# A change to a kernel

A Trainium2 kernel in raw Bass. Each change is traced through the code before it is run; then its result is given, and at the end why.

## The inputs

From the reference program:

~~~python
D_MODEL = 1024
BATCH = 1
SEQ = 1024
DEPTH = 1
D_SSM = D_MODEL // 2
SSM_GROUP = 16
N_SSM_GROUPS = D_SSM // SSM_GROUP
SSM_STATE = 64
HEAD_DIM = 64
D_ATTN = D_MODEL - D_SSM
N_HEADS = D_ATTN // HEAD_DIM
N_KV_HEADS = 2
GQA = N_HEADS // N_KV_HEADS
D_KV = N_KV_HEADS * HEAD_DIM
D_IN = D_SSM + D_ATTN + 6 * D_KV + 3 * N_HEADS
CMP_BLOCK = 32
CMP_STRIDE = 16
SEL_BLOCK = 64
SEL_TOPK = 16
N_LOCAL_BLOCKS = 2
WINDOW = 512
Q_BLOCK = 128
N_BUCKETS = 32
MAX_DISTANCE = 128
N_GROUPS = 4
EXPERTS_PER_GROUP = 8
TOPK_EXPERT = 2
D_EXPERT = D_MODEL // 4
EPS = 1e-6
NEG = -1e30
BIG = 1e9
kernel_name = 'hymba_s5_nsa_hier_moe_block'
~~~

The reference program's inputs, by name, type and shape:

~~~text
x: float32 [1, 1024, 1024]
norm1_g: float32 [1, 1024]
norm2_g: float32 [1, 1024]
final_g: float32 [1024]
w_in: float32 [1, 1024, 1816]
w_out: float32 [1, 1024, 1024]
ssm_a_re: float32 [1, 32, 64]
ssm_a_im: float32 [1, 32, 64]
ssm_b_re: float32 [1, 32, 64, 16]
ssm_b_im: float32 [1, 32, 64, 16]
ssm_c_re: float32 [1, 32, 16, 64]
ssm_c_im: float32 [1, 32, 16, 64]
ssm_d: float32 [1, 32, 16]
ssm_log_dt: float32 [1, 32]
ssm_w_glu: float32 [1, 512, 1024]
cmp_pos: float32 [1, 2, 32, 64]
cmp_w1: float32 [1, 2, 32, 64, 64]
cmp_w2: float32 [1, 2, 64, 64]
rel_bias: float32 [32, 8]
router_g_w: float32 [1, 1024, 4]
router_g_b: float32 [1, 4]
router_e_w: float32 [1, 4, 1024, 8]
router_e_b: float32 [1, 4, 8]
exp_w_gate: float32 [1, 4, 8, 1024, 256]
exp_w_up: float32 [1, 4, 8, 1024, 256]
exp_w_down: float32 [1, 4, 8, 256, 1024]
~~~

## The kernel

This version passes the check below. Parts that the changes do not touch are left out, as marked.

~~~python
from contextlib import ExitStack
import numpy as np
import concourse.bass as bass
from concourse import mybir
F32 = mybir.dt.float32
BF16 = mybir.dt.bfloat16
I32 = mybir.dt.int32
U32 = mybir.dt.uint32
ALU = mybir.AluOpType
ACT = mybir.ActivationFunctionType
AX = mybir.AxisListType
P = 128
T = 1024
D = 1024
NT = T // P
# ... lines 16 to 21 left out
HEADS, KV, HD = 8, 2, 64
GQA = HEADS // KV
CMP_BLOCK, CMP_STRIDE, WINDOW = 32, 16, 512
NCMP = (T - CMP_BLOCK) // CMP_STRIDE + 1
# ... lines 26 to 32 left out
CMP_TM = NCMP + 8 * (NT - 1)
CMP_Y = CMP_TM + 7
def bucket_of(dist):
    half = BUCKETS // 2
# ... lines 37 to 50 left out
def constants():
# ... lines 52 to 57 left out
    mats = {
        "ident": np.eye(P),
# ... lines 60 to 68 left out
        "seen": (q[:, None] >= CMP_BLOCK - 1) * 1.0,
    }
    at, cols = {}, 0
    for name, a in mats.items():
        at[name] = (cols, a.shape[1])
# ... lines 74 to 76 left out
    def __init__(self, eng, sem, n=0):
        self.eng, self.sem, self.n = eng, sem, n
# ... lines 79 to 87 left out
def bc(ap, n, at):
    dims = [list(d) for d in ap.ap]
    dims.insert(at, [0, n])
    return bass.AP(tensor=ap.tensor, offset=ap.offset, ap=dims)
def stage_project(nc, d, m, psum, sem, sb):
    w_view = d["w_in"][0].rearrange("(p k) n -> p k n", k=KD)
# ... lines 94 to 110 left out
    gates_raw = m["gates"]
# ... lines 112 to 114 left out
    t_done, t_out = sem("t_done"), sem("t_out")
# ... lines 116 to 122 left out
    w_dmas = [HEADS, 1, HEADS + 1, 2]
    loads = [(512, 512), (1024, 512), (1536, 280), (0, 512)]
    steps = []
    for n in range(4):
        steps += [("f", 0, n * P, m["qt"][:, n, :])]
# ... lines 128 to 139 left out
    with nc.Block() as block:
        @block.sync
        def _(sp):
            for i in range(NT):
# ... lines 144 to 146 left out
                if i == 1:
                    for h in range(HEADS):
                        c0 = (h % GQA) * P + (h // GQA) * HD
                        sp.dma_start(wring[:, 0, :, c0:c0 + HD], w_view[:, :, loads[0][0] + h * HD:loads[0][0] + h * HD + HD]
# ... lines 151 to 157 left out
        def _(gp):
# ... lines 159 to 175 left out
            for gh in range(2):
                src = d["ssm_log_dt"][0, gh * GL:gh * GL + GL]
                gp.dma_start(s5["dt"][gh * 64:gh * 64 + 64, 0], bc(src, 64, 0)).then_inc(s5_in, 16)
        @block.scalar
        def _(act):
            act.wait_ge(consts_in, 32)
            for i in range(NT):
                act.wait_ge(x_in[i % 2], 16 * (i // 2 + 1))
                if i >= 2:
                    act.wait_ge(t_done, 2 * (i - 1))
# ... lines 186 to 191 left out
            for k, (kind, load, n, half, dst) in enumerate(jobs):
                bank = psum[4 + k % 4]
                if k == 8:
                    act.wait_ge(exp_in, 1)
                    nc.scalar.activation(s5["dt"][:], s5["dt"][:], ACT.Exp).then_inc(exp_out, 1)
                if k == 10:
                    act.wait_ge(exp_in, 2)
                    nc.scalar.activation(s5["e"][:], s5["z"][:, 0:1], ACT.Exp).then_inc(exp_out, 1)
# ... lines 200 to 203 left out
                if kind == "f" and len(dst.shape) == 3:
                    if load == 1 and half == 0:
                        act.wait_ge(keys_zero, 2)
                    for v in range(KV):
                        ins = nc.scalar.copy(dst[v * HD:v * HD + HD, v], bank[v * HD:v * HD + HD])
                elif kind == "f":
                    ins = nc.scalar.mul(dst, bank[:], HD ** -0.5 if load == 0 else 1.0)
                elif load == 1:
                    ins = nc.scalar.copy(m["vs"][:, n], bank[:, 0:P])
                elif load == 2:
                    nc.scalar.activation(m["gates"][:, n], bank[:, P:P + 24], ACT.Sigmoid)
                    ins = nc.scalar.copy(m["vw"][:, n], bank[:, 0:P])
                else:
                    ins = nc.scalar.copy(m["u"][:].rearrange("p g (j h) -> p j g h", j=STEPS)[:, n],
                                         bank[:].rearrange("p (g h) -> p g h", h=GH))
                ins.then_inc(mm_out, 1)
        @block.tensor
        def _(pe):
            pe.wait_ge(consts_in, 32)
            for i in range(NT):
                pe.wait_ge(xn_ready, i + 1)
                for half in range(2):
                    n = 2 * i + half
                    if n >= 4:
                        pe.wait_ge(t_out, n - 3)
                    for k in range(4):
                        src = xn[:, i % 2, :].rearrange("p (q k) -> p k q", k=KD)[:, 4 * half + k]
                        ins = nc.tensor.transpose(psum[n % 4][:, k * P:k * P + P], src, m["ident"])
                    ins.then_inc(t_done, 1)
            pe.wait_ge(s5_in, 16 * 16)
            pe.wait_ge(t_out, 16)
            for ri in range(2):
                for t in range(2):
                    nc.tensor.transpose(psum[0][:, (2 * ri + t) * P:(2 * ri + t + 1) * P], craw[:, ri, t], m["ident"])
            for ri in range(2):
                ins = nc.tensor.transpose(psum[1][:, ri * 16:ri * 16 + 16], araw[:, ri], m["ident"][0:16, 0:16])
            ins.then_inc(raw_t, 1)
            for k, (kind, load, n, half, dst) in enumerate(jobs):
                bank, slot = psum[4 + k % 4], wring[:, load % 2]
# ... lines 243 to 246 left out
                for c in range(KD):
                    flags = dict(start=c == 0, stop=c == KD - 1)
                    if kind == "f":
                        ins = nc.tensor.matmul(bank[:], slot[:, c, n:n + P], ht[:, c, half * 512:half * 512 + 512], **flags)
                    elif load == 3:
                        tok = ht[:, c, :].rearrange("p (c j) -> p j c", j=STEPS)[:, n]
                        ins = nc.tensor.matmul(bank[:], tok, slot[:, c, :], **flags)
                    else:
                        c0, w = (3 * P, P) if load == 1 else (P, P + 24)
                        ins = nc.tensor.matmul(bank[:, 0:w], ht[:, c, n * P:n * P + P], slot[:, c, c0:c0 + w], **flags)
                ins.then_inc(mm_done, 1)
        @block.vector
        def _(dve):
# ... lines 260 to 267 left out
            for i in range(NT):
                if i + 1 < NT:
                    normalise(i + 1)
                for half in range(2):
                    n = 2 * i + half
                    dve.wait_ge(t_done, n + 1)
                    V.tensor_tensor(ht[:, 4 * half:4 * half + 4, i * P:i * P + P],
                                    psum[n % 4][:].rearrange("p (k q) -> p k q", k=4),
                                    bc(g1[:, 4 * half:4 * half + 4], P, 2), ALU.mult).then_inc(t_out, 1)
            s5_parameters(nc, dve, chain, m, s5, bri, cri, tmp, psum, s5_in, raw_t, exp_in, exp_out)
def inverse_root(nc, chain, out, root, ss, t):
    V = nc.vector
    chain.note(V.tensor_scalar(t[:, 0:1], ss, 1.0 / D, EPS, ALU.mult, ALU.add))
    chain(V.reciprocal(out, root))
# ... lines 282 to 285 left out
def s5_parameters(nc, dve, chain, m, s5, bri, cri, tmp, psum, s5_in, raw_t, exp_in, exp_out):
    V = nc.vector
# ... lines 288 to 294 left out
    def cmul(o_re, o_im, a_re, a_im, b_re, b_im, t):
        tt(o_re, a_re, b_re, ALU.mult)
        tt(t, a_im, b_im, ALU.mult)
        tt(o_re, o_re, t, ALU.subtract)
# ... lines 299 to 314 left out
    ts(t[:, 6], t[:, 6], rounder, None, ALU.subtract)
# ... lines 316 to 330 left out
    chain(V.reciprocal(t[:, 0], t[:, 0]))
# ... lines 332 to 336 left out
    tt(t[:, 0], t[:, 0], em[:, 0], ALU.subtract)
# ... lines 338 to 348 left out
    chain(V.reciprocal(den[:, 0], den[:, 0]))
# ... lines 350 to 357 left out
    cmul(m["bbar"][:, 0], m["bbar"][:, 1], bri[:, 0], bri[:, 1], bc(w[:, 0], GH, 2), bc(w[:, 1], GH, 2), tb)
# ... lines 359 to 362 left out
    for k in (1, 2, 4):
        cmul(pw[:, 0, k + 1:2 * k + 1], pw[:, 1, k + 1:2 * k + 1], pw[:, 0, 1:k + 1], pw[:, 1, 1:k + 1],
             bc(pw[:, 0, k], k, 1), bc(pw[:, 1, k], k, 1), tmp[:, 0:k * GL].rearrange("p (k g) -> p k g", k=k))
# ... lines 366 to 368 left out
    def m1_product(out, p_part, b_part):
        for j in range(STEPS):
            chain.note(V.tensor_tensor(out[:, :, j], bc(pw[:, p_part, STEPS - 1 - j], GH, 2), m["bbar"][:, b_part], ALU.mult))
# ... lines 372 to 374 left out
    tt(o[:, 0], o[:, 0], t4, ALU.subtract)
# ... lines 376 to 379 left out
    def c_product(out, p_part, c_part):
        for k in range(STEPS + 1):
            chain.note(V.tensor_tensor(out[:, :, k], bc(pw[:, p_part, k], GH, 2), cri[:, c_part], ALU.mult))
# ... lines 383 to 386 left out
    tt(q[:, 0], q[:, 0], t5, ALU.subtract)
# ... lines 388 to 391 left out
def stage_s5(nc, d, m, psum, sem, sb):
    V = nc.vector
# ... lines 394 to 409 left out
    t_done, t_out = sem("s5_t_done"), sem("s5_t_out")
# ... lines 411 to 417 left out
    with nc.Block() as block:
# ... lines 419 to 431 left out
        def _(act):
            for n in range(16):
                act.wait_ge(t_done, n + 1)
                dst = (ut[:, 4 * n:4 * n + 4] if n < 8 else
                       m1[:, (n - 8) // 4, 4 * ((n - 8) % 4):4 * ((n - 8) % 4) + 4])
                nc.scalar.copy(dst, psum[n % 2][:].rearrange("p (g c) -> p g c", g=4)).then_inc(t_out, 1)
            for n in range(8):
                act.wait_ge(taps_done, n + 1)
                nc.scalar.copy(taps[0:GH, 4 * n:4 * n + 4], psum[n % 2][0:GH].rearrange("p (g c) -> p g c", g=4)
# ... lines 441 to 454 left out
        def _(pe):
            for n in range(16):
                if n >= 2:
                    pe.wait_ge(t_out, n - 1)
                for k in range(4):
                    src = (m["u"][:, 4 * n + k] if n < 8 else m["m1t"][:, (n - 8) // 4, 4 * ((n - 8) % 4) + k])
                    ins = nc.tensor.transpose(psum[n % 2][:, k * P:k * P + P], src, m["ident"])
                ins.then_inc(t_done, 1)
            pe.wait_ge(t_out, 16)
# ... lines 464 to 475 left out
            for n in range(8):
                if n >= 2:
                    pe.wait_ge(taps_out, n - 1)
                for k in range(4):
                    g = 4 * n + k
                    gh, gl = g // GL, g % GL
                    half = slice(gh * 64, gh * 64 + 64)
# ... lines 483 to 488 left out
            for n in range(8):
# ... lines 490 to 492 left out
                gh, half = n % 2, slice((n % 2) * 64, (n % 2) * 64 + 64)
# ... lines 494 to 501 left out
            for n in range(8):
                if n >= 4:
                    pe.wait_ge(yt_out, n - 3)
                for k in range(4):
                    ins = nc.tensor.transpose(psum[n % 4][:, k * P:k * P + P],
                                              y_sb[:, 4 * (n % 2) + k, (n // 2) * P:(n // 2) * P + P], m["ident"])
# ... lines 508 to 520 left out
        def _(dve):
# ... lines 522 to 524 left out
            def cmul(o_re, o_im, a_re, a_im, b_re, b_im, t):
                tt(o_re, a_re, b_re, ALU.mult)
                tt(t, a_im, b_im, ALU.mult)
                tt(o_re, o_re, t, ALU.subtract)
                tt(o_im, a_re, b_im, ALU.mult)
                tt(t, a_im, b_re, ALU.mult)
                tt(o_im, o_im, t, ALU.add)
            def square(z, a, b):
                tt(a, z[:, 0], z[:, 1], ALU.mult)
                tt(b, z[:, 1], z[:, 1], ALU.mult)
                tt(z[:, 0], z[:, 0], z[:, 0], ALU.mult)
                tt(z[:, 0], z[:, 0], b, ALU.subtract)
                chain(V.tensor_scalar(z[:, 1], a, 2.0, None, ALU.mult))
            for _ in range(3):
                square(m["unit"], rot[:, 0], rot[:, 1])
            tt(rho[:, 0], m["decay"][:, 0], m["decay"][:, 0], ALU.mult)
            tt(rho[:, 1], rho[:, 0], rho[:, 0], ALU.mult)
            tt(rho[:, 0], rho[:, 1], rho[:, 1], ALU.mult)
            chain(V.memset(turn[:, 0, :, 0:1], 1.0))
            chain(V.memset(turn[:, 1, :, 0:1], 0.0))
            n = 1
            while n < CHUNKS:
                cmul(turn[:, 0, :, n:2 * n], turn[:, 1, :, n:2 * n], turn[:, 0, :, 0:n], turn[:, 1, :, 0:n],
                     bc(m["unit"][:, 0], n, 2), bc(m["unit"][:, 1], n, 2),
                     tmp[:, 0:GL * n].rearrange("p (g c) -> p g c", g=GL))
                n *= 2
                if n < CHUNKS:
                    square(m["unit"], rot[:, 0], rot[:, 1])
            for n in range(8):
                dve.wait_ge(v_done, n + 1)
                v = psum[4 + n % 4][:].rearrange("p (g r c) -> p g r c", g=2, r=2)
                wn = w[:, 2 * n:2 * n + 2]
                t = tmp[:, 0:512].rearrange("p (g r c) -> p g r c", g=2, r=2)
                chain.note(V.tensor_tensor(wn, v, bc(turn[:, 0, 2 * n:2 * n + 2], 2, 2), ALU.mult))
                V.tensor_tensor(t, v, bc(turn[:, 1, 2 * n:2 * n + 2], 2, 2), ALU.mult).then_inc(v_used, 1)
                dve.wait_ge(v_used, n + 1)
                chain.sync()
                chain.note(V.tensor_tensor(wn[:, :, 0], wn[:, :, 0], t[:, :, 1], ALU.add))
                tt(wn[:, :, 1], wn[:, :, 1], t[:, :, 0], ALU.subtract)
            dve.wait_ge(taps_out, 8)
            dve.wait_ge(skip_in, 16)
            tt(dmul, bc(m["ident"][0:GH, 0:GH], GROUPS, 1), bc(skip[:], GH, 2), ALU.mult)
            V.tensor_tensor(taps[0:GH, :, 0:GH], taps[0:GH, :, 0:GH], dmul, ALU.add).then_inc(taps_ready, 1)
            for gl in range(GL):
                for ri in range(2):
                    chain.note(V.tensor_tensor_scan(w[:, gl, ri], bc(rho[:, 0, gl:gl + 1], CHUNKS, 1)[:, :, 0], w[:, gl, ri],
                                                    0.0, ALU.mult, ALU.add))
            chain.sync()
            dve.wait_ge(m3_in, 16 * STEPS)
            chain(V.memset(s[:, :, :, 0:1], 0.0))
            for n in range(4):
                g4 = slice(4 * n, 4 * n + 4)
                t = tmp[:].rearrange("p (g r c) -> p g r c", g=4, r=2)
                chain.note(V.tensor_tensor(t, w[:, g4], bc(turn[:, 1, g4], 2, 2), ALU.mult))
                chain.sync()
                tt(w[:, g4], w[:, g4], bc(turn[:, 0, g4], 2, 2), ALU.mult)
                chain.note(V.tensor_tensor(s[:, g4, 0, 1:], w[:, g4, 0, 0:-1], t[:, :, 1, 0:-1], ALU.subtract))
                chain.sync()
                V.tensor_tensor(s[:, g4, 1, 1:], w[:, g4, 1, 0:-1], t[:, :, 0, 0:-1], ALU.add).then_inc(turned, 1)
                dve.wait_ge(turned, n + 1)
            for n in range(8):
                dve.wait_ge(yt_done, n + 1)
                dst = yt[:, n // 2].rearrange("p (c i) -> p i c", i=STEPS)[:, 4 * (n % 2):4 * (n % 2) + 4]
                V.tensor_copy(dst, psum[n % 4][:].rearrange("p (i c) -> p i c", i=4)).then_inc(yt_out, 1)
            for n in range(8):
                dve.wait_ge(sig_done, n + 1)
                V.tensor_tensor(m["ys"][:, n // 2, (n % 2) * 512:(n % 2) * 512 + 512], psum[2 + n % 2][:],
                                tmp[:, (n % 2) * 512:(n % 2) * 512 + 512], ALU.mult).then_inc(glu_out, 1)
def stage_compress(nc, d, m, psum, sem, sb):
    V = nc.vector
    near_cols, cmp_cols = NEAR_W, CMP_STRIDE * CMP_Y
    rows_d = nc.dram_tensor("bias_rows", (HEADS, near_cols + cmp_cols), F32, kind="Internal").ap()
    tables_buf = sb("tables", [P, near_cols + cmp_cols])
    tables = tables_buf[0:BUCKETS + 1]
    tabx = sb("tabx", [BUCKETS + 1, HEADS])
    rows = sb("rows", [HEADS, near_cols + cmp_cols])
    ctm = sb("ctm", [P, HEADS, CMP_TM])
    w1 = m["x1"][:].rearrange("p a b -> p (a b)").rearrange("p (i l f) -> p i l f", i=2, l=CMP_BLOCK)
    w2 = sb("w2", [P, 2, P])
    posraw = sb("posraw", [2 * CMP_BLOCK, 2, HD])
    win = m["wout"][:].rearrange("p a b -> p (a b)")[:, 0:4096].rearrange("p (i l n) -> p i l n", i=2, l=CMP_BLOCK)
    flipped = m["wout"][:].rearrange("p a b -> p (a b)")[:, 4096:4096 + HEADS * NEAR].rearrange("p (h k) -> p h k", h=HEADS)
    hid_b = sb("hid_b", [P, 2])
# ... lines 608 to 617 stand in the diff
    kv_done, kv_out = sem("kv_done"), sem("kv_out")
    qk_done, s_taken, s_ready, e_done = sem("c_qk_done"), sem("c_s_taken"), sem("c_s_ready"), sem("c_e_done")
    t_done, t_out, pv_done, o_out = sem("c_t_done"), sem("c_t_out"), sem("c_pv_done"), sem("c_o_out")
    flip_done = sem("flip_done")
    chain_s, act_s = sem("cmp_chain"), sem("cmp_act_chain")
    pieces = [(0, near_cols)] + [(near_cols + k * cmp_cols // 4, cmp_cols // 4) for k in range(4)]
    with nc.Block() as block:
        @block.sync
        def _(sp):
# ... lines 627 to 643 stand in the diff
            gp.wait_ge(rows_stored, 16)
            width = near_cols + cmp_cols
            for a in range(NT):
                src = bass.AP(tensor=rows_d.tensor, offset=near_cols + 7 - a,
                              ap=[[CMP_Y, CMP_STRIDE], [width, HEADS], [1, CMP_TM]])
                gp.dma_start(ctm[a * CMP_STRIDE:(a + 1) * CMP_STRIDE], src).then_inc(ctm_in, 16)
            src = bass.AP(tensor=rows_d.tensor, offset=0, ap=[[1, P], [width, HEADS], [1, NEAR]])
            gp.dma_start(flipped, src).then_inc(near_in, 16)
        @block.scalar
        def _(act):
            for n in range(2):
                act.wait_ge(hid_done, n + 1)
                nc.scalar.copy(hid_b[:, n:n + 1], psum[6 + n][:, NCMP:NCMP + 1]).then_inc(act_s, 1)
                act.wait_ge(act_s, n + 1)
# ... lines 658 to 678 stand in the diff
            pe.wait_ge(chain_s, 1)
# ... lines 680 to 690 stand in the diff
                ins.then_inc(hid_done, 1)
            pe.wait_ge(hid_out, 2)
            pe.wait_ge(rows_out, 5)
            nc.tensor.matmul(psum[0][:, 0:NCMP], w2[:, 0], hid[:, 0, 0:NCMP], start=True, stop=True)
# ... lines 695 to 719 stand in the diff
                for h in range(HEADS):
                    v = h // GQA
# ... lines 722 to 729 stand in the diff
        @block.vector
        def _(dve):
            chain = Chain(dve, chain_s)
            chain.note(V.memset(tabx[BUCKETS:BUCKETS + 1], MASKED))
            for n, (c0, w) in enumerate(pieces):
                dve.wait_ge(rows_done, n + 1)
                V.tensor_copy(rows[:, c0:c0 + w], psum[n][0:HEADS, 0:w]).then_inc(rows_out, 1)
            dve.wait_ge(pos_t, 1)
            for i, name in enumerate(("kct", "vct")):
                for l in range(CMP_BLOCK):
                    chain.note(V.tensor_copy(win[:, i, l, 0:NCMP], m[name][:, l:l + CMP_STRIDE * (NCMP - 1) + 1:CMP_STRIDE]))
                chain(V.tensor_copy(win[:, i, :, NCMP], psum[5][:, i * CMP_BLOCK:(i + 1) * CMP_BLOCK]))
# ... lines 742 to 774 stand in the diff
def stage_attend(nc, d, m, psum, sem, sb):
    V = nc.vector
    prob = sb("prob", [P, 2, T])
    pt = sb("pt", [P, 2, T])
    nmax = sb("nmax", [P, 2])
    sums = sb("sums", [P, 2, NT, HEADS])
    coef = sb("coef_o", [P, 2, HEADS])
    tmp = sb("att_tmp", [P, 512])
    qk_done, max_done, e_done = sem("qk_done"), sem("max_done"), sem("e_done")
    t_done, t_out, pv_done, o_out = sem("t_done2"), [sem("t_out_act"), sem("t_out_dve")], sem("pv_done"), sem("o_out")
    o_ready, at_done, at_out = sem("o_ready"), sem("at_done"), sem("at_out")
    chain_s = sem("att_chain")
    items = [(c, i + GQA * v, br) for c in range(NT) for i in range(GQA) for v in range(KV) for br in range(2)]
    def blocks(k):
        c, _, br = items[k]
        return list(range(0 if br == 0 else max(0, c - WINDOW // P), c + 1))
    rounds = []
    first_round = []
    for k in range(len(items)):
        b = blocks(k)
        first_round.append(len(rounds))
        rounds += [(k, b[n:n + 4], n) for n in range(0, len(b), 4)]
    first_round.append(len(rounds))
    scores_at = [psum_pair(psum, 0), psum_pair(psum, 2)]
    with nc.Block() as block:
        @block.sync
        def _(sp):
            sp.dma_start(m["wout"][:], d["w_out"][0].rearrange("(k p) n -> p k n", p=P)).then_inc(m["wout_in"], 16)
            sp.dma_start(m["x1"][:], d["x"][0].rearrange("(i p) n -> p i n", p=P)).then_inc(m["x_in"], 16)
        @block.gpsimd
        def _(gp):
            gp.dma_start(m["g2"], d["norm2_g"][0].rearrange("(p k) -> p k", k=KD)).then_inc(m["r_in"], 16)
            gp.dma_start(m["rw"][:, :, 0:NG], d["router_g_w"][0].rearrange("(p k) n -> p k n", k=KD)).then_inc(m["r_in"], 16)
            for g in range(NG):
                gp.dma_start(m["rw"][:, :, NG + g * EPG:NG + g * EPG + EPG],
                             d["router_e_w"][0, g].rearrange("(p k) n -> p k n", k=KD)).then_inc(m["r_in"], 16)
            gp.dma_start(m["rb"][:, 0:NG], bc(d["router_g_b"][0], P, 0)).then_inc(m["r_in"], 16)
            gp.dma_start(m["rb"][:, NG:], bc(d["router_e_b"][0].rearrange("g e -> (g e)"), P, 0)).then_inc(m["r_in"], 16)
        def evict(eng, copy, r):
            k, b, n0 = rounds[r]
            if k >= 2:
                eng.wait_ge(pv_done, k - 1)
            eng.wait_ge(t_done, r + 1)
            copy(pt[:, k % 2, n0 * P:(n0 + len(b)) * P], psum[4 + r % 2][:, 0:len(b) * P]).then_inc(t_out[r % 2], 1)
        @block.scalar
        def _(act):
            for k, (c, h, br) in enumerate(items):
                act.wait_ge(max_done, k + 1)
                if k >= 2:
                    act.wait_ge(t_done, first_round[k - 1])
                n = len(blocks(k)) * P
                nc.scalar.activation(prob[:, k % 2, 0:n], scores_at[k % 2][:, 0:n], ACT.Exp, bias=nmax[:, k % 2:k % 2 + 1],
                                     accum_out=sums[:, br, c, h:h + 1]).then_inc(e_done, 1)
                for r in range(first_round[k], first_round[k + 1]):
                    if r % 2 == 0:
                        evict(act, nc.scalar.copy, r)
        @block.tensor
        def _(pe):
            def scores(k):
                c, h, br = items[k]
                keys = (m["ksz"] if br == 0 else m["kwz"])[:, h // GQA]
                if k >= 2:
                    pe.wait_ge(e_done, k - 1)
                b = blocks(k)
                for n in range(0, len(b), 4):
                    w = min(4, len(b) - n) * P
                    k0 = b[n] * P
                    ins = nc.tensor.matmul(scores_at[k % 2][:, n * P:n * P + w], m["qt"][:, h % GQA, c * P:c * P + P],
                                           keys[:, k0:k0 + w], start=True, stop=True)
                ins.then_inc(qk_done, 1)
            def transposes(k):
                pe.wait_ge(e_done, k + 1)
                for r in range(first_round[k], first_round[k + 1]):
                    if r >= 2:
                        pe.wait_ge(t_out[r % 2], (r - 2) // 2 + 1)
                    _, b, n0 = rounds[r]
                    for n in range(len(b)):
                        ins = nc.tensor.transpose(psum[4 + r % 2][:, n * P:n * P + P],
                                                  prob[:, k % 2, (n0 + n) * P:(n0 + n + 1) * P], m["ident"])
                    ins.then_inc(t_done, 1)
            def outputs(k):
                c, h, br = items[k]
                vals = m["vs"] if br == 0 else m["vw"]
                last = first_round[k + 1] - 1
                for r in range(max(first_round[k], last - 1), last + 1):
                    pe.wait_ge(t_out[r % 2], r // 2 + 1)
                if h == 0 and c >= 1:
                    pe.wait_ge(o_out, 2 * c)
                b = blocks(k)
                for n, kb in enumerate(b):
                    ins = nc.tensor.matmul(psum[6 + br][:, h * HD:h * HD + HD], pt[:, k % 2, n * P:n * P + P],
                                           vals[:, kb, (h // GQA) * HD:(h // GQA) * HD + HD], start=n == 0, stop=n == len(b) - 1)
                ins.then_inc(pv_done, 1)
            scores(0)
            for k in range(len(items)):
                if k + 1 < len(items):
                    scores(k + 1)
                transposes(k)
                if k >= 1:
                    outputs(k - 1)
            outputs(len(items) - 1)
            for c in range(NT):
                pe.wait_ge(o_ready, c + 1)
                if c < 2:
                    pe.wait_ge(t_out[0], (len(rounds) + 1) // 2)
                    pe.wait_ge(t_out[1], len(rounds) // 2)
                else:
                    pe.wait_ge(at_out, c - 1)
                for n in range(4):
                    ins = nc.tensor.transpose(psum[4 + c % 2][:, n * P:n * P + P], m["oacc"][:, c, n * P:n * P + P], m["ident"])
                ins.then_inc(at_done, 1)
        @block.vector
        def _(dve):
            chain = Chain(dve, chain_s)
            def biased(k):
# ... lines 890 to 897 left out
                if k >= 2:
                    dve.wait_ge(e_done, k - 1)
                V.tensor_reduce(nmax[:, k % 2:k % 2 + 1], s[:, 0:n], axis=AX.X, op=ALU.max, negate=True).then_inc(max_done, 1)
            biased(0)
            for k, (c, h, br) in enumerate(items):
# ... lines 903 to 908 left out
                if ended and ended[1:] == (HEADS - 1, 1):
                    mix(nc, dve, chain, m, psum, ended[0], k, pv_done, sums, coef, tmp, o_out, o_ready)
            mix(nc, dve, chain, m, psum, NT - 1, len(items), pv_done, sums, coef, tmp, o_out, o_ready)
            for c in range(NT):
                dve.wait_ge(at_done, c + 1)
                V.tensor_copy(m["at"][:, :, c * P:c * P + P], psum[4 + c % 2][:].rearrange("p (b q) -> p b q", b=4)
                              ).then_inc(at_out, 1)
# ... lines 916 to 918 left out
def mix(nc, dve, chain, m, psum, c, products, pv_done, sums, coef, tmp, o_out, o_ready):
    V = nc.vector
    heads = "p (h e) -> p h e"
    dve.wait_ge(pv_done, products)
    chain(V.reciprocal(coef[:], sums[:, :, c]))
    gates = m["gates"][:, c].rearrange("p (h b) -> p b h", b=3)
    chain(V.tensor_tensor(coef[:], coef[:], gates[:, 1:3], ALU.mult))
    for br in range(2):
        V.tensor_tensor(tmp[:].rearrange(heads, h=HEADS), psum[6 + br].rearrange(heads, h=HEADS),
                        bc(coef[:, br], HD, 2), ALU.mult).then_inc(o_out, 1)
        dve.wait_ge(o_out, 2 * c + br + 1)
        ins = V.tensor_tensor(m["oacc"][:, c], m["oacc"][:, c], tmp[:], ALU.add)
# ... lines 931 to 935 left out
def stage_out(nc, d, m, psum, sem, sb):
    V = nc.vector
# ... lines 938 to 946 left out
    t_done, t_out, l_done, l_out = sem("t2_done"), sem("t2_out"), sem("l_done"), sem("l_out")
    chain_s = sem("out_chain")
    xn_rows = m["xn_rows"].rearrange("(i p) n -> i p n", p=P)
    with nc.Block() as block:
# ... lines 951 to 973 left out
        def _(pe):
# ... lines 975 to 983 left out
            def transposes(i):
                pe.wait_ge(xn_ready, i + 1)
                for half in range(2):
                    n = 2 * i + half
                    if n >= 2:
                        pe.wait_ge(t_out, n - 1)
                    for k in range(4):
                        src = xn[:, i % 2, :].rearrange("p (q k) -> p k q", k=KD)[:, 4 * half + k]
                        ins = nc.tensor.transpose(psum[4 + half][:, k * P:k * P + P], src, m["ident"])
                    ins.then_inc(t_done, 1)
            def route(i):
                pe.wait_ge(t_out, 2 * i + 2)
# ... lines 996 to 1013 left out
        def _(dve):
# ... lines 1015 to 1027 left out
            for i in range(NT):
                dve.wait_ge(root_done, i + 1)
                inverse_root(nc, chain, rstd[:, i:i + 1], root[:, i:i + 1], ss[:, i:i + 1], newton)
                if i >= 2:
                    dve.wait_ge(stored[i % 2], 16 * (i // 2))
                    dve.wait_ge(t_done, 2 * (i - 1))
# ... lines 1034 to 1040 left out
                for half in range(2):
                    n = 2 * i + half
                    dve.wait_ge(t_done, n + 1)
                    V.tensor_tensor(h2t[:, i % 2, 4 * half:4 * half + 4], psum[4 + half].rearrange("p (k q) -> p k q", k=4),
                                    bc(m["g2"][:, 4 * half:4 * half + 4], P, 2), ALU.mult).then_inc(t_out, 1)
# ... lines 1046 to 1049 left out
def stage_route(nc, d, m, psum, sem, sb):
    V = nc.vector
# ... lines 1052 to 1078 left out
    with nc.Block() as block:
        @block.scalar
        def _(act):
            act.wait_ge(exp_in, 1)
            nc.scalar.activation(gt[:], gt[:], ACT.Exp).then_inc(exp_out, 1)
            nc.scalar.activation(s1["x"][:], s1["x"][:], ACT.Exp).then_inc(exp_out, 1)
# ... lines 1085 to 1088 left out
            nc.tensor.matmul(psum[0][:, 0:NT * E], m["before"], sel[:].rearrange(flat), start=True, stop=False)
# ... lines 1090 to 1098 left out
        def _(dve):
# ... lines 1100 to 1104 left out
            def reduce(o, a, op):
                chain(V.tensor_reduce(o, a, axis=AX.X, op=op))
            def top(o, l, t, n, best):
                reduce(best, l, ALU.max)
                tt(t, l, bc(best, n, 2), ALU.is_equal)
                tt(t, t, bc(m["first8"][:, 0:n], NT, 1), ALU.mult)
                reduce(s1["ms"][:], t, ALU.max)
                tt(o, t, bc(s1["ms"][:], n, 2), ALU.is_equal)
# ... lines 1113 to 1115 left out
            tt(lw[:], lx, bc(gsel[:], EPG, 3), ALU.mult)
# ... lines 1117 to 1121 left out
            tt(gt[:], lg, bc(s1["gmax"][:], NG, 2), ALU.subtract)
            tt(s1["x"][:], s1["l2"][:], s1["l1"][:], ALU.subtract)
            dve.sem_inc(exp_in, 1)
            for k in range(2):
                tt(pick[:, k].rearrange("p i (g e) -> p i g e", g=NG), bc(gsel[:], EPG, 3), bc(oh[:, k], NG, 2), ALU.mult)
# ... lines 1127 to 1135 left out
            chain(V.reciprocal(m["coef"][:, :, 0], s1["inv"][:]))
# ... lines 1137 to 1140 left out
            tt(over[:], bc(cnt[:], 7, 2), bc(m["over"][:, 0:7], E, 1), ALU.is_gt)
            reduce(nov[:], over[:], ALU.add)
            chain(V.tensor_tensor_scan(ovend[:], m["ones"][:, 0:E], nov[:], 0.0, ALU.mult, ALU.add))
            tt(ovbase[:], ovend[:], nov[:], ALU.subtract)
            ts(ovbase[:], ovbase[:], float(E - 1), ALU.add)
            for name, src in (("pos", None), ("eid", m["row"][:, 0:E]), ("base", ovbase[:])):
                for k in range(2):
                    tt(prod[:], pick[:, k], pos[:] if src is None else bc(src, NT, 1), ALU.mult)
# ... lines 1149 to 1151 left out
            tt(cm[:], bc(c["pos"], 7, 2), bc(m["over"][:, 0:7], 2 * NT, 1), ALU.is_ge)
# ... lines 1153 to 1156 left out
            tt(c["base"], c["base"], c["eid"], ALU.subtract)
# ... lines 1158 to 1162 left out
            tt(tile_hot[:], bc(c["eid"], tiles, 2), bc(m["row"][:, 0:tiles], 2 * NT, 1), ALU.is_equal)
            tt(tile_hot[:], tile_hot[:], bc(c["val"], tiles, 2), ALU.mult)
            for k in range(2):
                tt(row_hot[:, k * NT:k * NT + NT], bc(ch["pos"][:, k], P, 2), bc(m["row"], NT, 1), ALU.is_equal)
                dve.sem_inc(hot_ready, 1)
            tt(ovt[:], bc(ovend[:], 16, 1), bc(m["row"][:, 0:16], E, 2), ALU.is_le)
# ... lines 1169 to 1177 left out
def load_gate_up(nc, d, m, eng, e, b):
    for k, name in enumerate(("exp_w_gate", "exp_w_up")):
        src = d[name][0].rearrange("g e (p k) f -> (g e) p k f", k=KD)[bass.ds(e, 1)]
        eng.dma_start(m["wgu"][:, b, :, k * DE:k * DE + DE], src.rearrange("a p k f -> p (a k) f")).then_inc(m["w_in"][b], 16)
def load_down(nc, d, m, eng, e, b):
    src = d["exp_w_down"][0].rearrange("g e (p k) n -> (g e) p k n", k=2)[bass.ds(e, 1)]
    eng.dma_start(m["wd"][:, b], src.rearrange("a p k f -> p (a k) f")).then_inc(m["w_in"][b], 16)
# ... lines 1185 to 1187 left out
def stage_experts(nc, d, m, psum, sem, sb):
    V = nc.vector
# ... lines 1190 to 1198 left out
    s = {n: sem("e_" + n) for n in "x_t x_out gu act hid h_t h_out y_done y_act y_dve idx zeroed let_go".split()}
    w_in = m["w_in"]
# ... lines 1201 to 1217 left out
    def pe_x(pe, n, b, wait):
        for half in range(2):
            if wait:
                pe.wait_ge(s["x_out"], 2 * n - 1 + half)
            for k in range(4):
                src = xg[:, b, :].rearrange("p (q k) -> p k q", k=KD)[:, 4 * half + k]
                ins = nc.tensor.transpose(psum[half][:, k * P:k * P + P], src, m["ident"])
# ... lines 1225 to 1230 left out
    def pe_down(pe, n, b, p, wait):
        pe.wait_ge(s["hid"], n + 1)
        for k in range(2):
            ins = nc.tensor.transpose(psum[4 + p][:, k * P:k * P + P],
                                      hid[:, p, :].rearrange("p (q k) -> p k q", k=2)[:, k], m["ident"])
# ... lines 1236 to 1240 left out
        for half in range(2):
# ... lines 1242 to 1245 left out
    def act_tile(act, n, p, wait):
# ... lines 1247 to 1249 left out
        nc.scalar.copy(hidt[:, p].rearrange("p k q -> p (k q)"), psum[4 + p][:, 0:2 * P]).then_inc(s["h_out"], 1)
# ... lines 1251 to 1253 left out
        nc.scalar.copy(y[:, p, 0:512], psum[6]).then_inc(s["y_act"], 1)
    def dve_x(dve, n, p):
        for half in range(2):
            dve.wait_ge(s["x_t"], 2 * n + 1 + half)
            V.tensor_tensor(xt[:, p, 4 * half:4 * half + 4], psum[half].rearrange("p (k q) -> p k q", k=4),
                            bc(m["g2"][:, 4 * half:4 * half + 4], P, 2), ALU.mult).then_inc(s["x_out"], 1)
# ... lines 1260 to 1282 left out
    with nc.Block() as block:
# ... lines 1284 to 1297 left out
        def _(gp):
# ... lines 1299 to 1302 left out
            nc.gpsimd.memset(xg[:], 0.0).then_inc(s["zeroed"], 1)
            gp.wait_ge(s["zeroed"], 1)
# ... lines 1305 to 1326 left out
        def _(pe):
            pe.wait_ge(x_in[0], 16)
            pe_x(pe, 0, 0, False)
            def body(i, n, u, last):
                pe.wait_ge(w_in[u], 48 * (i + 1))
# ... lines 1332 to 1338 left out
            def over(k):
                pe.wait_ge(x_in[0], 16 * k + 16 * (groups + 1))
                pe_x(pe, k + E, 0, True)
                pe.wait_ge(w_in[0], 48 * k + 48 * (groups + 1))
# ... lines 1343 to 1367 left out
def stage_final(nc, d, m, psum, sem, sb, out):
    V = nc.vector
# ... lines 1370 to 1383 left out
    with nc.Block() as block:
        @block.sync
        def _(sp):
            sp.dma_start(fg[:], bc(d["final_g"], P, 0)).then_inc(fg_in, 16)
# ... lines 1388 to 1424 left out
def build(nc, d, out, tap=None, upto=99):
    with ExitStack() as ctx:
        banks = ctx.enter_context(nc.psum_tensor("banks", [P, 8 * 512], F32))
        psum = [banks[:, i * 512:(i + 1) * 512] for i in range(8)]
        def sem(name):
            return ctx.enter_context(nc.semaphore(name))
# ... lines 1431 to 1438 left out
        consts, at, _ = constants()
# ... lines 1440 to 1452 left out
        m["w_in"] = [sem(f"e_w{n}") for n in range(UN)]
        with ExitStack() as most:
# ... lines 1455 to 1461 left out
            m["qt"] = part("p (b t) -> p b t", 4 * T, b=4)
            m["at"] = m["qt"]
            for name in ("kct", "vct"):
                m[name] = part("p t -> p t", T)
            for name in ("ksz", "kwz"):
                m[name] = part("p (v t) -> p v t", KV * T, v=KV)
# ... lines 1468 to 1473 left out
            m["near"] = part("p (h k) -> p h k", HEADS * NEAR, h=HEADS)
            m["oacc"] = part("p (i n) -> p i n", NT * 512, i=NT)
            m["wgu"] = shared[:, 0:before].rearrange("p (b k n) -> p b k n", b=UN, k=KD)
            m["wd"] = shared[:, before:].rearrange("p (b k n) -> p b k n", b=UN, k=2)
            with ExitStack() as attn:
                m["gates"] = allocator(attn)("gates", [P, NT, 3 * HEADS])
# ... lines 1480 to 1504 left out
INPUTS = ['x', 'norm1_g', 'norm2_g', 'final_g', 'w_in', 'w_out', 'ssm_a_re', 'ssm_a_im', 'ssm_b_re', 'ssm_b_im',
          'ssm_c_re', 'ssm_c_im', 'ssm_d', 'ssm_log_dt', 'ssm_w_glu', 'cmp_pos', 'cmp_w1', 'cmp_w2', 'rel_bias',
# ... lines 1507 to 1520 left out
~~~

## The check

Each version is built for the chip and then run in the instruction-level simulator with its race detector on. The run must end, and the outputs must be finite and agree with the reference within bounds. A version can fail by a data race, a semaphore race, a deadlock, NaN or inf, wrong values, a read of memory that it has not written, or a refusal by the build. The simulator fills memory that was never written with NaN and refuses most reads of bytes that still belong to an earlier tile.

## Change 1, to the kernel above

~~~diff
--- before.py
+++ after.py
@@ -608,10 +608,11 @@
     hid = sb("hid", [P, 2, 64])
     kc = sb("kc", [P, KV, 64])
     vc = sb("vc", [64, P])
-    sc = sb("sc", [P, 2, HEADS, NCMP])
+    sc = sb("sc", [P, 3, HEADS, NCMP])
     pt = tables_buf[0:64, 0:2 * HEADS * P].rearrange("p (s h q) -> p s h q", s=2, h=HEADS)
-    stat = sb("cmp_stat", [P, 2, 3, HEADS])
-    tab_in, w_in, zeroed = sem("tab_in"), sem("cmp_w_in"), sem("cmp_zeroed")
+    stat = sb("cmp_stat", [P, 3, 4, HEADS])
+    tab_in, pos_in, zeroed = sem("tab_in"), sem("cmp_pos_in"), sem("cmp_zeroed")
+    w_in = [sem("cmp_wk_in"), sem("cmp_wv_in")]
     rows_done, rows_out, rows_stored, ctm_in, near_in = (sem(x) for x in ("rows_done", "rows_out", "rows_stored", "ctm_in", "near_in"))
     pos_t, pos_out = sem("pos_t"), sem("pos_out")
     win_ready, hid_done, hid_out = sem("win_ready"), sem("hid_done"), sem("hid_out")
@@ -627,17 +628,20 @@
             sp.dma_start(tables, d["tables"]).then_inc(tab_in, 16)
             sp.dma_start(tabx[0:BUCKETS], d["rel_bias"]).then_inc(tab_in, 16)
             for v in range(KV):
-                sp.dma_start(posraw[:, v], d["cmp_pos"][0].rearrange("i l e -> (i l) e")).then_inc(w_in, 16)
-            sp.wait_ge(zeroed, 3)
+                sp.dma_start(posraw[:, v], d["cmp_pos"][0].rearrange("i l e -> (i l) e")).then_inc(pos_in, 16)
             for i in range(2):
                 for v in range(KV):
                     half = slice(v * HD, v * HD + HD)
-                    sp.dma_start(w1[half, i, :, half], d["cmp_w1"][0, i].rearrange("l e f -> e l f")).then_inc(w_in, 16)
-                    sp.dma_start(w2[half, i, half], d["cmp_w2"][0, i]).then_inc(w_in, 16)
+                    sp.dma_start(w1[half, i, :, half], d["cmp_w1"][0, i].rearrange("l e f -> e l f")).then_inc(w_in[i], 16)
+                    sp.dma_start(w2[half, i, half], d["cmp_w2"][0, i]).then_inc(w_in[i], 16)
         @block.gpsimd
         def _(gp):
-            nc.gpsimd.memset(w1, 0.0).then_inc(zeroed, 1)
-            nc.gpsimd.memset(w2[:], 0.0).then_inc(zeroed, 1)
+            for i in range(2):
+                for v in range(KV):
+                    half, other = slice(v * HD, v * HD + HD), slice(HD - v * HD, P - v * HD)
+                    nc.gpsimd.memset(w1[half, i, :, other], 0.0).then_inc(zeroed, 1)
+                    nc.gpsimd.memset(w2[half, i, other], 0.0).then_inc(zeroed, 1)
+            gp.wait_ge(zeroed, 8)
             nc.gpsimd.memset(kc[:], 0.0).then_inc(zeroed, 1)
             gp.wait_ge(rows_out, 5)
             gp.dma_start(rows_d, rows[:]).then_inc(rows_stored, 16)
@@ -658,21 +662,23 @@
                 nc.scalar.activation(hid[:, n, 0:NCMP], psum[6 + n][:, 0:NCMP], ACT.Gelu_apprx_tanh,
                                      bias=hid_b[:, n:n + 1]).then_inc(hid_out, 1)
             act.wait_ge(kv_done, 1)
-            act.wait_ge(zeroed, 3)
+            act.wait_ge(zeroed, 9)
             for v in range(KV):
                 nc.scalar.copy(kc[v * HD:v * HD + HD, v, 0:NCMP], psum[0][v * HD:v * HD + HD, 0:NCMP]).then_inc(kv_out, 1)
             nc.scalar.copy(vc[0:NCMP], psum[1][0:NCMP, 0:P]).then_inc(kv_out, 1)
-            for c in range(NT + 1):
-                if c < NT:
-                    act.wait_ge(s_ready, c + 1)
-                    nc.scalar.activation(sc[:, c % 2], sc[:, c % 2], ACT.Exp).then_inc(e_done, 1)
-                if c > 0:
-                    for k in range(2):
-                        act.wait_ge(t_done, 2 * (c - 1) + k + 1)
-                        if c - 1 >= 2:
-                            act.wait_ge(pv_done, c - 2)
-                        nc.scalar.copy(pt[0:NCMP, (c - 1) % 2, 4 * k:4 * k + 4],
-                                       psum[4 + k][0:NCMP].rearrange("p (h q) -> p h q", h=4)).then_inc(t_out, 1)
+            def exps(c):
+                act.wait_ge(s_ready, c + 1)
+                nc.scalar.activation(sc[:, c % 3], sc[:, c % 3], ACT.Exp).then_inc(e_done, 1)
+            exps(0)
+            for c in range(NT):
+                if c + 1 < NT:
+                    exps(c + 1)
+                for k in range(2):
+                    act.wait_ge(t_done, 2 * c + k + 1)
+                    if c >= 2:
+                        act.wait_ge(pv_done, c - 1)
+                    nc.scalar.copy(pt[0:NCMP, c % 2, 4 * k:4 * k + 4],
+                                   psum[4 + k][0:NCMP].rearrange("p (h q) -> p h q", h=4)).then_inc(t_out, 1)
         @block.tensor
         def _(pe):
             pe.wait_ge(tab_in, 32)
@@ -680,11 +686,13 @@
             for n, (c0, w) in enumerate(pieces):
                 ins = nc.tensor.matmul(psum[n][0:HEADS, 0:w], tabx[:], tables[:, c0:c0 + w], start=True, stop=True)
                 ins.then_inc(rows_done, 1)
-            pe.wait_ge(w_in, 16 * 10)
+            pe.wait_ge(pos_in, 16 * KV)
             nc.tensor.transpose(psum[5][:, 0:2 * CMP_BLOCK], posraw[:].rearrange("p v e -> p (v e)"),
                                 m["ident"][0:2 * CMP_BLOCK, 0:2 * CMP_BLOCK]).then_inc(pos_t, 1)
             for i in range(2):
                 pe.wait_ge(win_ready, i + 1)
+                pe.wait_ge(w_in[i], 16 * 2 * KV)
+                pe.wait_ge(zeroed, 4 * (i + 1))
                 for l in range(CMP_BLOCK):
                     ins = nc.tensor.matmul(psum[6 + i][:, 0:NCMP + 1], w1[:, i, l], win[:, i, l],
                                            start=l == 0, stop=l == CMP_BLOCK - 1)
@@ -695,25 +703,13 @@
             nc.tensor.matmul(psum[1][0:NCMP, 0:P], hid[:, 1, 0:NCMP], w2[:, 1], start=True, stop=True).then_inc(kv_done, 1)
             pe.wait_ge(kv_out, 3)
             def scores(c):
-                if c >= 2:
-                    pe.wait_ge(s_taken, 2 * (c - 1))
+                if c >= 4:
+                    pe.wait_ge(s_taken, c - 3)
                 for h in range(HEADS):
-                    v = h // GQA
-                    bank = psum[2 * (c % 2) + v]
-                    ins = nc.tensor.matmul(bank[:, (h % GQA) * 64:(h % GQA) * 64 + NCMP],
-                                           m["qt"][:, h % GQA, c * P:c * P + P], kc[:, v, 0:NCMP], start=True, stop=True)
+                    ins = nc.tensor.matmul(psum[c % 4][:, h * 64:h * 64 + NCMP],
+                                           m["qt"][:, h % GQA, c * P:c * P + P], kc[:, h // GQA, 0:NCMP], start=True, stop=True)
                 ins.then_inc(qk_done, 1)
-            scores(0)
-            for c in range(NT):
-                if c + 1 < NT:
-                    scores(c + 1)
-                pe.wait_ge(e_done, c + 1)
-                for k in range(2):
-                    if c >= 1:
-                        pe.wait_ge(t_out, 2 * (c - 1) + k + 1)
-                    for h in range(4 * k, 4 * k + 4):
-                        ins = nc.tensor.transpose(psum[4 + k][0:NCMP, (h % 4) * P:(h % 4) * P + P], sc[:, c % 2, h], m["ident"])
-                    ins.then_inc(t_done, 1)
+            def outputs(c):
                 pe.wait_ge(t_out, 2 * c + 2)
                 if c >= 2:
                     pe.wait_ge(o_out, c - 1)
@@ -722,8 +718,23 @@
                     ins = nc.tensor.matmul(psum[6 + c % 2][:, h * HD:h * HD + HD], pt[0:NCMP, c % 2, h],
                                            vc[0:NCMP, v * HD:v * HD + HD], start=True, stop=True)
                 ins.then_inc(pv_done, 1)
+            scores(0)
+            scores(1)
+            for c in range(NT):
+                if c + 2 < NT:
+                    scores(c + 2)
+                pe.wait_ge(e_done, c + 1)
+                for k in range(2):
+                    if c >= 1:
+                        pe.wait_ge(t_out, 2 * (c - 1) + k + 1)
+                    for h in range(4 * k, 4 * k + 4):
+                        ins = nc.tensor.transpose(psum[4 + k][0:NCMP, (h % 4) * P:(h % 4) * P + P], sc[:, c % 3, h], m["ident"])
+                    ins.then_inc(t_done, 1)
+                if c >= 1:
+                    outputs(c - 1)
+            outputs(NT - 1)
             pe.wait_ge(near_in, 16)
-            pe.wait_ge(s_taken, 2 * NT)
+            pe.wait_ge(s_taken, NT)
             for n in range(4):
                 ins = nc.tensor.matmul(psum[n], m["flip"], flipped[:, 2 * n:2 * n + 2].rearrange("p h k -> p (h k)"), start=True, stop=True)
                 ins.then_inc(flip_done, 1)
@@ -742,33 +753,38 @@
                 dve.sem_inc(win_ready, 1)
             dve.wait_ge(ctm_in, 16 * NT)
             def scored(c):
-                s = sc[:, c % 2]
+                s = sc[:, c % 3]
                 dve.wait_ge(qk_done, c + 1)
-                if c >= 2:
-                    dve.wait_ge(t_done, 2 * (c - 1))
+                if c >= 3:
+                    dve.wait_ge(t_done, 2 * (c - 2))
                 m0 = 8 * (NT - 1 - c)
-                for v in range(KV):
-                    V.tensor_tensor(s[:, v * GQA:v * GQA + GQA],
-                                    psum[2 * (c % 2) + v][:, 0:256].rearrange("p (h n) -> p h n", h=GQA)[:, :, 0:NCMP],
-                                    ctm[:, v * GQA:v * GQA + GQA, m0:m0 + NCMP], ALU.add).then_inc(s_taken, 1)
-                dve.wait_ge(s_taken, 2 * (c + 1))
-                chain(V.tensor_reduce(stat[:, c % 2, 0], s, axis=AX.X, op=ALU.max))
-                V.tensor_tensor(s, s, bc(stat[:, c % 2, 0], NCMP, 2), ALU.subtract).then_inc(s_ready, 1)
+                V.tensor_tensor(s, psum[c % 4].rearrange("p (h n) -> p h n", h=HEADS)[:, :, 0:NCMP],
+                                ctm[:, :, m0:m0 + NCMP], ALU.add).then_inc(s_taken, 1)
+                dve.wait_ge(s_taken, c + 1)
+                chain(V.tensor_reduce(stat[:, c % 3, 0], s, axis=AX.X, op=ALU.max))
+                V.tensor_tensor(s, s, bc(stat[:, c % 3, 0], NCMP, 2), ALU.subtract).then_inc(s_ready, 1)
+            def factors(c):
+                total, inverse, factor = (stat[:, c % 3, n] for n in (1, 2, 3))
+                dve.wait_ge(e_done, c + 1)
+                chain(V.tensor_reduce(total, sc[:, c % 3], axis=AX.X, op=ALU.add))
+                chain(V.reciprocal(inverse, total))
+                gate = m["gates"][:, c].rearrange("p (h b) -> p b h", b=3)[:, 0]
+                chain(V.tensor_tensor(factor, inverse, gate, ALU.mult))
+                if c == 0:
+                    chain(V.tensor_scalar(factor, factor, m["seen"], None, ALU.mult))
+            def taken(c):
+                dve.wait_ge(pv_done, c + 1)
+                V.tensor_tensor(m["oacc"][:, c].rearrange("p (h e) -> p h e", h=HEADS),
+                                psum[6 + c % 2][:].rearrange("p (h e) -> p h e", h=HEADS),
+                                bc(stat[:, c % 3, 3], HD, 2), ALU.mult).then_inc(o_out, 1)
             scored(0)
             for c in range(NT):
                 if c + 1 < NT:
                     scored(c + 1)
-                dve.wait_ge(e_done, c + 1)
-                chain(V.tensor_reduce(stat[:, c % 2, 1], sc[:, c % 2], axis=AX.X, op=ALU.add))
-                chain(V.reciprocal(stat[:, c % 2, 1], stat[:, c % 2, 1]))
-                gate = m["gates"][:, c].rearrange("p (h b) -> p b h", b=3)[:, 0]
-                chain(V.tensor_tensor(stat[:, c % 2, 2], stat[:, c % 2, 1], gate, ALU.mult))
-                if c == 0:
-                    chain(V.tensor_scalar(stat[:, 0, 2], stat[:, 0, 2], m["seen"], None, ALU.mult))
-                dve.wait_ge(pv_done, c + 1)
-                V.tensor_tensor(m["oacc"][:, c].rearrange("p (h e) -> p h e", h=HEADS),
-                                psum[6 + c % 2][:].rearrange("p (h e) -> p h e", h=HEADS),
-                                bc(stat[:, c % 2, 2], HD, 2), ALU.mult).then_inc(o_out, 1)
+                factors(c)
+                if c >= 1:
+                    taken(c - 1)
+            taken(NT - 1)
             for n in range(4):
                 dve.wait_ge(flip_done, n + 1)
                 chain.note(V.tensor_copy(m["near"][:, 2 * n:2 * n + 2].rearrange("p h k -> p (h k)"), psum[n]))
~~~

### Trace

1. Hunks in order.
- Buffers: `sc` goes to 3 slots, `stat` to `[P, 3, 4, HEADS]`; `w_in` splits into `pos_in` and `w_in[0..1]`.
- sync: the `w1`/`w2` DMAs lose `wait_ge(zeroed, 3)`.
- gpsimd: eight off-diagonal memsets replace two full ones, then a wait for 8, then the `kc` memset.
- scalar: `zeroed` 9; `exps(c + 1)` precedes the copies of chunk c.
- tensor: `pos_in`, per-i weight and `zeroed` waits; scores of one chunk fill one bank `psum[c % 4]`; outputs lag one trip; the final `s_taken` wait is NT.
- vector: `scored`, `factors` and `taken`, with slot c % 3.

2. Do memset and DMA overlap now that the wait is gone? For v=0, `half` is 0:64 and `other` is `slice(64, 128)`. For v=1, `half` is 64:128 and `other` is `slice(0, 64)`. The DMA writes columns `half`, the memset columns `other`, on the same partitions. The bytes are disjoint and together cover all 128x128 of every (i, l) and of `w2`. No NaN is left and no byte has two writers. The DMA runs are 256 B, below the 512 B at which the Trainium skill's DMA page says SDMA does read-modify-write; the kernel's `wring` loads also write 256 B runs, which does not prove safety on silicon. These destination runs hold only their own bytes, and no printed line shows the modelled write extending beyond them.

3. Semaphore totals. `pos_in`: 2 DMAs x 16 = 32, and the wait is `16 * KV` = 32. `w_in[i]`: 2 v x 2 DMAs x 16 = 64, and the wait is `16 * 2 * KV` = 64. Both waits need the full total, so no partial DMA increments can satisfy them. `w2` is first read after both i trips, so both totals have arrived.

4. `zeroed`: four memsets for i=0 (w1, w2, w1, w2) give 4, four for i=1 give 8, `kc` gives 9. PE waits 4 then 8, ACT waits 9. Could a later memset supply the fourth count? Each Q7 core finishes its share of N before N+1, and completion needs all eight cores, as the Trainium skill's GPSIMD page describes; hence memset 5 cannot complete before memset 4. The ninth is also behind `gp.wait_ge(zeroed, 8)`. The counts mean what the waits assume.

5. Setup banks. Rows use banks 0-4, drained by `rows_out` 5. Bank 5 holds the position transpose; DVE copies it into `win` before `win_ready` 2, which PE awaits before any chunk transpose. Banks 6 and 7 are released by `hid_out` 2, banks 0 and 1 by `kv_out` 3. So scores(0) to scores(3) meet free banks 0-3 without an `s_taken` wait.

6. Shape of scores: h*64 to h*64+63 ends at 511 for h=7, inside one 2 KiB bank. Every matmul is a lone `start=True, stop=True`, with disjoint columns, so cleared bits harm no accumulation. DVE reads `p (h n)` with h=8, n=64, cut to 63. `ctm` starts at m0=56 for c=0 and ends at 119 = CMP_TM. Only one tensor input is in PSUM. The K operand is still `kc[:, h // GQA]`, zero-padded, so head mapping is unchanged.

7. Score bank reuse. scores(4) writes bank 0 after `s_taken` 1, the read by scored(0). scores(7) writes bank 3 after `s_taken` 4, the read by scored(3). The flips into banks 0-3 await `s_taken` 8, and exactly eight increments now exist.

8. `sc` reuse. scored(3) writes slot 0 after `t_done` 2, both transposes of chunk 0. scored(7) writes slot 1 after `t_done` 10, chunks 0-4 transposed; slot 1 last held chunk 4. The DVE sum in factors(c-3) is chained before this, and its `e_done` wait covers the exp. ACT's exp of chunk c follows `s_ready` c+1, so it inherits that order.

9. `pt`, banks 4 and 5. transposes(c) half k waits `t_out` 2(c-1)+k+1: the copy of the same bank for c-1. ACT's copy of chunk 2 into pt slot 0 waits `pv_done` 1, which is outputs(0). For c=7 it waits 6, covering outputs(5), same slot. outputs(c) waits `t_out` 2c+2, both copies. Does transposing chunk c+1 first overwrite `pt`? It writes PSUM only, and ACT sends it to the other slot.

10. Banks 6 and 7. outputs(2) waits `o_out` 1 = taken(0); outputs(7) waits 6 = taken(5). Same banks each time, so PE never writes under the DVE read.

11. `stat`. taken(c) reads index 3 of slot c%3 in trip c+1. factors(c+3) rewrites it in trip c+3, with chained waits in between. Indices 1, 2, 3 hold total, inverse, factor, each chained before the next reads it. The `seen` scaling still applies only at c=0. taken(0) comes after factors(1), in slot 1, so slot 0 survives. Index 0 is rewritten by scored(3), well after taken(0) on the same FIFO with waits between.

12. Deadlock by hand.
- Start: PE scores 0, 1, 2; DVE scored(0), scored(1); ACT exp 0, 1. PE transposes chunk 0 after `e_done` 1, ACT copies; PE issues scores(3), transposes chunk 1, then outputs(0) on `t_out` 2.
- DVE trip 1: scored(2), factors(1) on `e_done` 2, taken(0) on `pv_done` 1. ACT's copies of chunk 1 sit behind exp 2, which needs scored(2), issued before taken(0).
- Middle, c=4: ACT exp 5 needs scored(5), which follows taken(2), `pv_done` 3. outputs(2) is in PE trip 3 and needs `t_out` 6 (copies of chunk 2, behind exp 3) and `o_out` 1. All are earlier. scored(5) also needs `t_done` 6, chunks 0-2. PE's scores(6) needs `s_taken` 3.
- End: ACT copies chunk 7 with no exp ahead; outputs(7) needs `t_out` 16 and `o_out` 6; taken(7) needs `pv_done` 8.
Every edge points backwards; the loop drains.

13. Space: `sc` adds 2016 B per partition and `stat` 192 B. The total cannot be formed, as the allocator calls are left out; two more semaphores likewise cannot be totalled. Operands: memsets of 64 partitions starting at 0 or 64, in SBUF, are legal for GpSimd.

14. Weighing. No wait is short by a count, no slot is reused early, and the values keep their formula. The riskiest new access is the PE read of `w1` after DMA and memset run side by side; `w_in[i]` at 64 with `zeroed` at 4*(i+1) closes it. The remaining doubts are the unseen space total and how finely the detector separates interleaved columns. The forecast is a pass.

Verdict before the run: it passes the check (chance of passing: 85 in 100).

### Result

The version passed the check.

## Why change 1 passed

A near version failed with a data race:

~~~text
RaceCondition: Serialization hazard (Pool instruction with Q7 core 0 writing SBUF partitions 64-79 then Pool instruction with Q7 core 4 writing SBUF partitions 64-79): the earlier instruction is Pool instruction #33 and engine Pool is only synchronized with Pool instructions through #25 when the current instruction issues; two Q7 cores both reading, or both writing, the same 16 SBUF partitions at the same time can corrupt data and hang the Pool engine (seen on trn2 hardware). Make the Pool engine wait for the earlier instruction's completion before it issues the current one.
Earlier instruction:
[cut]
~~~

From that version to this one:

~~~diff
--- before.py
+++ after.py
@@ -642,4 +642,5 @@
                     nc.gpsimd.memset(w1[half, i, :, other], 0.0).then_inc(zeroed, 1)
                     nc.gpsimd.memset(w2[half, i, other], 0.0).then_inc(zeroed, 1)
+            gp.wait_ge(zeroed, 8)
             nc.gpsimd.memset(kc[:], 0.0).then_inc(zeroed, 1)
             gp.wait_ge(rows_out, 5)
~~~

The place most open to breakage is the Pool queue, where half-partition memsets are followed by a full one. For v = 1, `nc.gpsimd.memset(w2[half, i, other], 0.0)` starts at partition 64. Q7 cores are counted from the operand's start partition, so core 0 writes partitions 64-79. `nc.gpsimd.memset(kc[:], 0.0)` starts at 0 over 128 partitions, so core 4 writes 64-79. These are different cores and different buffers, but the same 16 partitions.

`gp.wait_ge(zeroed, 8)` stands between them and needs all eight earlier memsets complete. The near version differs only by lacking that line, and its message names exactly this overlap, core 0 then core 4 on 64-79. The rule comes from the message. The pair is likely the last v = 1 `w2` memset and the `kc` memset; the message gives only #33, and synchronization through #25.

The eight memsets need no wait among themselves under this rule. Each covers 64 partitions, so cores 0-3 serve 0-63 or 64-127, and no partition changes core. The kernel before the change was protected by its starts: `w1`, `w2[:]` and `kc[:]` all began at 0, one core map throughout.

The DMA and memset halves of `w1` and `w2` are disjoint bytes, joined for PE by `w_in[i]` and `zeroed`. A chip run of this version: not run.

The trace in hindsight. The forecast was right. Steps 7 to 12 carried the pipeline part: reuse waits recount correctly, for example scores(7) on `s_taken` 4, scored(7) on `t_done` 10, outputs(7) on `o_out` 6. Step 4 quoted `gp.wait_ge(zeroed, 8)` but used it only for the count of nine; the change of core on partitions 64-79 was never considered, and step 13 checked those starts only for legality. Step 13's space and semaphore totals rested on left-out lines; the pass settles both for this build. It also settles, for the checker only, step 14's doubt about interleaved columns. Step 2's 256 B runs on silicon stay open.

To carry over. When full-height Pool memsets are split into partition ranges with other start partitions, map each Q7 core from each operand's start and look for a completion wait or an explicit drain wherever an earlier and a later Pool instruction have different cores both reading, or both writing, the same 16 partitions, even if the buffers differ.
